# A change to a kernel

A Trainium2 kernel in Tile. Each change is traced through the code before it is run; then its result is given, and at the end why.

## The inputs

From the reference program:

~~~python
D_MODEL = 2048
BATCH = 1
SEQ = 256
DEPTH = 2
CHUNK = 64
N_META = 16
D_FF = 4 * D_MODEL
MIX_WIDTH = D_MODEL
POOL_WIDTH = MIX_WIDTH // 2
POOL_WINDOWS = (2, 4, 8, 16)
POOL_GROUP = POOL_WIDTH // len(POOL_WINDOWS)
SSM_WIDTH = MIX_WIDTH - POOL_WIDTH
SSM_GROUP_CH = 16
SSM_GROUPS = SSM_WIDTH // SSM_GROUP_CH
SSM_STATE = 64
DT_MIN = 0.001
DT_MAX = 0.1
HEAD_DIM = 128
N_HEADS = D_MODEL // HEAD_DIM
N_KV_HEADS = 4
KV_GROUP = N_HEADS // N_KV_HEADS
IDX_HEADS = 16
IDX_DIM = 64
ROPE_THETA = 500000.0
ROPE_FRAC = 4
TOPK_MAX = 256
Q_BLOCK = 128
EPS = 1e-6
N_EVEN = (DEPTH + 1) // 2
N_ODD = DEPTH // 2
Q_W = N_HEADS * HEAD_DIM
KV_W = N_KV_HEADS * HEAD_DIM
IQ_W = IDX_HEADS * IDX_DIM
C_IN_WIDTH = Q_W + 2 * KV_W + IQ_W + IDX_DIM + IDX_HEADS
kernel_name = 'hybrid_pool_s5_dsa_block'
_drawn_inputs = setup_inputs
def setup_inputs(seed: int = 0) -> dict:
    key = jax.random.key(seed)
    ks = jax.random.split(key, 24)
    f32 = jnp.float32
    def nrm(k, shape, s):
        return jax.random.normal(k, shape, f32) * s
    n_idx = jnp.arange(SSM_STATE, dtype=f32)
    return {
        'x': nrm(ks[0], (BATCH, SEQ, D_MODEL), 1.0),
        'meta': nrm(ks[1], (N_META, D_MODEL), 1.0),
        'norm_g': 1.0 + nrm(ks[2], (DEPTH, 4, D_MODEL), 0.02),
        'ab_w_in': nrm(ks[3], (N_EVEN, D_MODEL, MIX_WIDTH), D_MODEL ** -0.5),
        'pool_w': nrm(ks[4], (N_EVEN, len(POOL_WINDOWS), POOL_GROUP, POOL_GROUP), POOL_GROUP ** -0.5),
        'pool_scale': 1.0 + nrm(ks[5], (N_EVEN, POOL_WIDTH), 0.02),
        's5_lambda_re': -0.5 + nrm(ks[6], (N_EVEN, SSM_GROUPS, SSM_STATE), 0.01),
        's5_lambda_im': math.pi * n_idx + nrm(ks[7], (N_EVEN, SSM_GROUPS, SSM_STATE), 0.01),
        's5_log_dt': jax.random.uniform(ks[8], (N_EVEN, SSM_GROUPS), f32, math.log(DT_MIN), math.log(DT_MAX)),
        's5_b_re': nrm(ks[9], (N_EVEN, SSM_GROUPS, SSM_STATE, SSM_GROUP_CH), (2.0 * SSM_GROUP_CH) ** -0.5),
        's5_b_im': nrm(ks[10], (N_EVEN, SSM_GROUPS, SSM_STATE, SSM_GROUP_CH), (2.0 * SSM_GROUP_CH) ** -0.5),
        's5_c_re': nrm(ks[11], (N_EVEN, SSM_GROUPS, SSM_GROUP_CH, SSM_STATE), (2.0 * SSM_STATE) ** -0.5),
        's5_c_im': nrm(ks[12], (N_EVEN, SSM_GROUPS, SSM_GROUP_CH, SSM_STATE), (2.0 * SSM_STATE) ** -0.5),
        's5_d': nrm(ks[13], (N_EVEN, SSM_GROUPS, SSM_GROUP_CH), 1.0),
        's5_w_glu': nrm(ks[14], (N_EVEN, SSM_WIDTH, SSM_WIDTH), SSM_WIDTH ** -0.5),
        'ab_w_out': nrm(ks[15], (N_EVEN, MIX_WIDTH, D_MODEL), MIX_WIDTH ** -0.5),
        'c_w_in': nrm(ks[16], (N_ODD, D_MODEL, C_IN_WIDTH), D_MODEL ** -0.5),
        'c_w_out': nrm(ks[17], (N_ODD, Q_W, D_MODEL), Q_W ** -0.5),
        'mlp_w1': nrm(ks[18], (DEPTH, D_MODEL, D_FF), D_MODEL ** -0.5),
        'mlp_w2': nrm(ks[19], (DEPTH, D_FF, D_MODEL), D_FF ** -0.5),
    }
def setup_inputs(seed=0):
    import zlib
    import numpy as np
    out = dict(_drawn_inputs(seed))
    spreads = {}
    factors = {}
    for name, (base, spread) in spreads.items():
        noise = np.random.default_rng([zlib.crc32(name.encode()), seed]).standard_normal(out[name].shape)
        drawn = base * np.exp(spread * noise) if base else spread * noise
        out[name] = __import__('jax').numpy.asarray(drawn.astype(out[name].dtype))
    for name, factor in factors.items():
        out[name] = (out[name] * factor).astype(out[name].dtype)
    return out
~~~

## The kernel

This version passes the check below. Parts that the changes do not touch are left out, as marked.

~~~python
import math
from contextlib import ExitStack, nullcontext
import numpy as np
import concourse.bass as bass
import concourse.tile as tile
from concourse import mybir
F32 = mybir.dt.float32
F32R = mybir.dt.float32r
I32 = mybir.dt.int32
AF = mybir.ActivationFunctionType
ALU = mybir.AluOpType
AX = mybir.AxisListType.X
MULT, ADD, SUB, MAX = ALU.mult, ALU.add, ALU.subtract, ALU.max
T = 272
D = 2048
META = 16
CHUNK = 64
EPS = 1e-6
NCH = 16
WINDOWS = (2, 4, 8, 16)
L = 8
NK = T // L
NUNIT = 8
TOPK = 64
NH = 16
HD = 128
NEG = -3.0e38
MASKED = 1.0e30
MAGIC = 12582912.0
N_HALF = 684
def f32split(x, bits):
    m, e = math.frexp(x)
    return math.ldexp(math.floor(m * 2 ** bits) / 2 ** bits, e)
class Stream:
    def __init__(self, nc, tc, wall, raw, wp):
        self.nc, self.tc, self.wall, self.raw, self.wp, self.hold = nc, tc, wall, raw, wp, None
        self.plan = []
        self.last = None
        self.marks = []
    def slots(self, pool, bufs, first=True):
        x, y = [(pool, bufs)] * bufs, [(self.wp, 4)] * 4
        self.pools, self.start = x + y if first else y + x, len(self.plan)
    def mark(self, label):
        self.marks.append((label, self.last.ins.name))
    def next(self, what, size=1024, whole=False):
        nc, i = self.nc, len(self.plan)
        self.plan.append(what)
        src = self.raw.tile([128, 1024], F32, name="wraw")
        n = 256 if i == 0 else 1024
        for o in range(0, 1024, n):
            nc.sync.dma_start(out=src[:, o:o + n], in_=self.wall[i][:, o:o + n])
        if whole:
            return src
        if self.hold and i >= self.hold[0]:
            with self.tc.issue_after(self.hold[1]), self.tc.issue_after(self.hold[2]):
                return self.parts(i, src, size)
        return self.parts(i, src, size)
    def parts(self, i, src, size):
        nc = self.nc
        hl, bufs = self.pools[(i - self.start) % len(self.pools)]
        hi = hl.tile([128, 1024], F32R, name="whi", bufs=bufs)
        lo = hl.tile([128, 1024], F32R, name="wlo", bufs=bufs)
        n = 256 if i == 0 else size
        for o in range(0, size, n):
            x = slice(o, o + n)
            nc.scalar.activation(out=hi[:, x], in_=src[:, x], func=AF.Copy)
            nc.vector.tensor_tensor(out=lo[:, x], in0=src[:, x], in1=hi[:, x].bitcast(F32), op=SUB)
        return hi, lo
def build(ctx, nc, tc, A, out, dbg=None, stop=None):
    vec, act, pe, sp, pool = nc.vector, nc.scalar, nc.tensor, nc.sync, nc.gpsimd
    sq = nc.gpsimd
    dbg = dbg or (lambda name, ap: None)
    keep = ctx.enter_context(tc.tile_pool(name="keep", bufs=1))
    resid = ctx.enter_context(tc.tile_pool(name="resid", bufs=2))
    apool = ctx.enter_context(tc.tile_pool(name="apool", bufs=4))
    wr = ctx.enter_context(tc.tile_pool(name="wr", bufs=4))
    small = ctx.enter_context(tc.tile_pool(name="small", bufs=3))
    tmp = ctx.enter_context(tc.tile_pool(name="tmp", bufs=4))
    mm = ctx.enter_context(tc.tile_pool(name="mm", bufs=2, space=bass.MemoryType.PSUM))
    sd = ctx.enter_context(tc.tile_pool(name="sd", bufs=4, space=bass.MemoryType.PSUM))
    dram = ctx.enter_context(tc.tile_pool(name="dram", bufs=1, space=bass.MemoryType.DRAM))
    wp = ctx.enter_context(tc.tile_pool(name="wp", bufs=4))
    st = Stream(nc, tc, A["wall"], wr, wp)
    ones = keep.tile([128, 128], F32, name="ones")
    vec.memset(ones, 1.0)
    eps = keep.tile([128, 1], F32, name="eps")
    vec.memset(eps, EPS)
    act.activation(out=eps, in_=eps, func=AF.Copy)
    g_t = keep.tile([128, 2, 4, NCH], F32, name="g_t")
    act.dma_start(out=g_t, in_=A["gT"])
    h = [resid.tile([128, 8, T], F32, name="h") for _ in range(2)]
    def load_h(c, n=4, queue=sp):
        queue.dma_start(out=h[c // 8][:, c % 8:c % 8 + n, :], in_=A["hT"][:, c:c + n, :])
    load_h(0, 1)
    load_h(1, 1)
    load_h(2, 2, act)
    ident = keep.tile([128, 128], F32, name="ident")
    spare = keep.tile([128, 1], F32, name="spare")
    vec.memset(spare, 1.0)
    def hx(c, t0=0):
        return h[c // 8][:, c % 8, t0:]
    def hx2(c, k, t0=0):
        return h[c // 8][:, c % 8:c % 8 + k, t0:]
    def pt2():
        return mm.tile([128, 2, 512], F32, name="mm")
    def ps1():
        return sd.tile([128, 512], F32, name="sd")
    def busy(o, k, after=None):
        with tc.high_priority(600):
            for _ in range(k):
                with tc.issue_after(after) if after else nullcontext():
                    after = pe.matmul(out=o[:, 384:512], lhsT=ones, rhs=ones, start=True, stop=True, skip_group_check=True).ins
    class Pair:
        def __init__(self, wide):
            self.t = [pt2()] if wide else [ps1(), ps1()]
        def m(self, i):
            return self.t[0][:, i, :] if len(self.t) == 1 else self.t[i]
        def spans(self, n):
            if len(self.t) == 1:
                return [(0, 2, self.t[0][:, :, :n])]
            return [(i, 1, x[:, None, :n]) for i, x in enumerate(self.t)]
    def tt(out, in0, in1, op):
        return vec.tensor_tensor(out=out, in0=in0, in1=in1, op=op)
    def soon():
        return tc.high_priority(600)
    def stt(out, in0, scalar, in1, op0, op1):
        return vec.scalar_tensor_tensor(out=out, in0=in0, scalar=scalar, in1=in1, op0=op0, op1=op1)
    def tsc(out, in0, s1, s2, op0, op1=None):
        if op1 is None:
            vec.tensor_scalar(out=out, in0=in0, scalar1=s1, scalar2=None, op0=op0)
        else:
            vec.tensor_scalar(out=out, in0=in0, scalar1=s1, scalar2=s2, op0=op0, op1=op1)
    def copy(out, in_, scale=1.0):
        return act.activation(out=out, in_=in_, func=AF.Copy, scale=scale)
    def split(hi, lo, src):
        copy(hi, src)
        tt(lo, src, hi.bitcast(F32), SUB)
    def three(o, wh, wl, ah, al, first, last):
        pe.matmul(out=o, lhsT=wh, rhs=ah, start=first, stop=False)
        pe.matmul(out=o, lhsT=wh, rhs=al, start=False, stop=False)
        st.last = pe.matmul(out=o, lhsT=wl, rhs=ah, start=False, stop=last)
    def linear(name, groups, kcs, actf, n, row0=0, col0=0, before=None, mid=None, m_outer=False):
        pts = [Pair(i < 2 and not m_outer) for i in range(len(groups))]
        nq = len(kcs) // 4
        def product(pt, w, q, i, m):
            s = slice(i * 256 + m * 128, i * 256 + m * 128 + 128)
            three(pt.m(m)[:, :n], w[0][:, s], w[1][:, s], *actf(kcs[4 * q + i]),
                  q == 0 and i == 0, q == nq - 1 and i == 3)
        for q in range(nq):
            if before:
                before(q)
            for pt, g in zip(pts, groups):
                w = st.next((name, row0 + q * 512, 4, col0 + g * 256, 256))
                if mid and pt is pts[0]:
                    mid(q)
                for i, m in [(i, m) for m in range(2) for i in range(4)] if m_outer and q == nq - 1 else \
                        [(i, m) for i in range(4) for m in range(2)]:
                    product(pt, w, q, i, m)
        return pts
    class Sums:
        def __init__(self, n, late=2):
            self.n, self.late, self.squares = n, late, []
            self.acc = small.tile([128, T], F32, name="sqacc", bufs=2)
        def add(self, c, src):
            n = self.n
            if c == 0:
                act.activation(out=self.acc[:, :n], in_=src, func=AF.Square)
                return
            sq = tmp.tile([128, T], F32, name="sq", tag="t1", bufs=4)
            act.activation(out=sq[:, :n], in_=src, func=AF.Square)
            if c < NCH - self.late:
                tt(self.acc[:, :n], self.acc[:, :n], sq[:, :n], ADD)
            else:
                self.squares.append(sq)
        def totals(self, w, t0=0, runs=4):
            ps = ps1()
            parts = [self.acc] + self.squares
            for j, x in enumerate(parts):
                for i in range(runs):
                    self.end = pe.matmul(out=ps[:w, i:i + 1], lhsT=x[:, t0 + i * w:t0 + i * w + w], rhs=ones[:, 0:1],
                                         start=j == 0 and i == 0, stop=j == len(parts) - 1, skip_group_check=True)
            return ps
    def rstd_from(ps, w, n=4):
        v, s, r, t = (small.tile([128, 4], F32, name=x)[:w, :n] for x in ("nv", "ns", "nr", "nt"))
        act.activation(out=s, in_=ps[:w, :n], func=AF.Sqrt, bias=eps[:w], scale=1.0 / D)
        tsc(v, ps[:w, :n], 1.0 / D, EPS, MULT, ADD)
        vec.reciprocal(out=r, in_=s)
        stt(t, r, -0.5, r, MULT, MULT)
        tt(t, t, v, MULT)
        stt(r, t, 1.5, r, ADD, MULT)
        return r
    def root_table(last):
        with tc.issue_after(last.ins):
            act.activation(out=spare, in_=spare, func=AF.Sqrt)
    def bcast(r, w, ps=None):
        ps = ps or ps1()
        dg = tmp.tile([128, T], F32, name="dg", tag="t1", bufs=4)[:w, :4 * w]
        tt(dg.rearrange("p (i q) -> p i q", i=4), ident[:w, None, :w].to_broadcast([w, 4, w]),
           r[:, :, None].to_broadcast([w, 4, w]), MULT)
        bcast.last = pe.matmul(out=ps[:, :4 * w], lhsT=ones[:w, :], rhs=dg, start=True, stop=True, skip_group_check=True)
        return ps[:, :4 * w]
    def keep_bcast(r, w):
        o = small.tile([128, T], F32, name="rb", bufs=2)
        copy(o[:, :4 * w], bcast(r, w))
        return o
    def act_tiles():
        hi = [apool.tile([128, 8, T], F32R, name="a") for _ in range(2)]
        lo = [apool.tile([128, 8, T], F32R, name="a") for _ in range(2)]
        return hi, lo
    def acts(hl, t0=0, n=None):
        hi, lo = hl
        n = n or T - t0
        return lambda c: (hi[c // 8][:, c % 8, t0:t0 + n], lo[c // 8][:, c % 8, t0:t0 + n])
    def normed_split(layer, i, c, hl, t0=0):
        hi, lo = hl[0][c // 8][:, c % 8, t0:], hl[1][c // 8][:, c % 8, t0:]
        g = g_t[:, layer, i, c:c + 1]
        x = copy(hi, hx(c, t0), scale=g)
        stt(lo, hx(c, t0), g, hi.bitcast(F32), MULT, SUB)
        return x
    def residual(layer, i, mix, sums, t0, after):
# ... lines 221 to 229 left out
        kept = small.tile([128, T], F32, name="rb", bufs=2)[:, :n]
        def quarter(q):
            for c in (0, 1, 2) if q == 0 else (4 * q, 4 * q + 2):
# ... lines 233 to 236 left out
                t = tmp.tile([128, 2, T], F32, name="rt", tag="t2", bufs=4)[:, :k, :n]
# ... lines 238 to 244 left out
    def mlp(layer, a, t0, hpool, quarter):
# ... lines 246 to 248 left out
        sums = Sums(n, 0)
        facc = [resid.tile([128, 8, T], F32, name="acc") for _ in range(2)]
        def fx(c, k):
            return facc[c // 8][:, c % 8:c % 8 + k, :n]
        osums = Sums(n)
        w1, w2 = f"w1_{layer}", f"w2_{layer}"
        def squares(q):
            if q < 4:
                quarter(q)
            for c in range(max(0, 4 * q - 4), 4 * q):
                sums.add(c, hx(c, t0))
        for b in range(4):
            fh = [hpool.tile([128, 8, T], F32R, name="f") for _ in range(2)]
            fl = [hpool.tile([128, 8, T], F32R, name="f") for _ in range(2)]
            sets = [[0, 1, 2]] + [[g] for g in range(3, 8)] if b == 0 else [[g] for g in range(8)]
            for gs in sets:
                pts = linear(w1, gs, range(16), aget, n, col0=b * 2048, before=squares if r is None else None)
                raws = {}
                if r is None:
                    for g, pt in zip(gs, pts):
                        for m, k, x in pt.spans(n):
                            raws[g, m] = tmp.tile([128, 2, T], F32, name="rl", tag="t2", bufs=4)[:, :k, :n]
# ... lines 271 to 277 left out
                for g, pt in zip(gs, pts):
                    for m, k, x in pt.spans(n):
# ... lines 280 to 284 left out
                        else:
                            rl = tmp.tile([128, 2, T], F32, name="rl", tag="t2", bufs=4)[:, :k, :n]
# ... lines 287 to 310 left out
        return fx, osums
    def by_tokens(get, pts, name, row, col, qs, t_outer=False):
        ws = [st.next((name, row + 256 * q, 2, col, 512)) for q in qs]
        order = [(j, i, t) for j in range(len(qs)) for i in range(2) for t in range(2)]
        for j, i, t in sorted(order, key=lambda x: x[2]) if t_outer else order:
            (hi, lo), c = ws[j], 2 * qs[j] + i
            ah, al = get(c)
            s, w = slice(128 * t, 128 * t + 128), slice(512 * i, 512 * i + 512)
            three(pts[t], ah[:, s], al[:, s], hi[:, w], lo[:, w], c == 0, c == NCH - 1)
    def tail(b, fget, facc):
        f = [x.rearrange("p c t -> p (c t)")[:, :D] for x in facc]
        if b == 3:
            ht = [apool.tile([128, 8, T], F32, name="a").rearrange("p c t -> p (c t)")[:, :D] for _ in range(2)]
            gb = apool.tile([128, 8, T], F32, name="a").rearrange("p c t -> p (c t)")[:, :D]
# ... lines 325 to 331 left out
        ss = small.tile([128, 2, 4], F32, name="ss", bufs=1)
        for g in range(4):
# ... lines 334 to 341 left out
            for t in range(2):
# ... lines 343 to 347 left out
                if b == 3:
                    sq = tmp.tile([128, 2 * T], F32, name="sq", tag="t2", bufs=4)[:, :512]
                    act.activation(out=sq, in_=x, func=AF.Square, accum_out=ss[:, t, g:g + 1])
                    fg = tmp.tile([128, 2 * T], F32, name="fg", tag="t2", bufs=4)[:, :512] if end else x
# ... lines 352 to 354 left out
                if end:
                    r = rstd_from(ss[:, t, 3:4], 128, 1)
                    for o in range(0, D, 512):
                        y = slice(o, o + 512)
                        stt(f[t][:, y], fg if y == s else f[t][:, y], r, ht[t][:, y], MULT, ADD)
                        sp.dma_start(out=out[128 * t:128 * t + 128, y], in_=f[t][:, y])
    def mixer0(mx):
        a = act_tiles()
        aget = acts(a)
        kd = dram.tile([NUNIT, 128, 15 * 16], F32, name="kd")
        qd = dram.tile([NUNIT, 2, 64, 4, 2, 128], F32, name="qd")
        lam = mx.tile([128, 3, 32], F32, name="lam")
        U = mx.tile([128, 64, NK], F32, name="U")
        S = mx.tile([128, NK, 64], F32, name="S")
        un = resid.tile([128, 8, T], F32, name="acc")
        w = T // 4
        tags = {"q": 2, "w": 1, "p": 2, "m1": 2, "qq": 2, "ut": 2}
        same = {"qq": "m1", "qr": "q", "yt": "ut", "pwa": "q", "pwb": "w"}
        def st_tile(name):
            tag = same.get(name, name)
            return mx.tile([128, 4 * T if tag == "p" else 1024], F32, name=name, tag=tag, bufs=tags[tag])[:, :1024]
        sums0 = Sums(T, 0)
        def squares(q):
            for c in range(4 * q, 4 * q + 4):
                sums0.add(c, hx(c))
        def prepare(q):
            if q == 0:
                act.dma_start(out=lam, in_=A["lam"])
                sq.dma_start(out=ident, in_=A["ident"])
            for c in range(4 * q, 4 * q + 4):
                normed_split(0, 0, c, a)
            if q:
                squares(q - 1)
        def ahead(q):
            if q < 3:
                load_h(4 * q + 4)
        def u_out(gs, pts):
            for g, pt in zip(gs, pts):
                for m, k, x in pt.spans(T):
                    tt(un[:, 2 * g + m:2 * g + m + k, :], x, rb[:, None, :].to_broadcast([128, k, T]), MULT)
        def u_in(i):
            with soon():
                ut = st_tile("ut")[:NK].rearrange("p (g j c) -> p j g c", g=8, j=L)
                for x in range(2):
                    pa = ps1()
                    for j in range(4):
                        pe.transpose(pa[:NK, 128 * j:128 * j + 128], un[:, i, 4 * x + j::L], ident)
                    copy(ut[:, 4 * x:4 * x + 4], pa[:NK, :].rearrange("p (j g c) -> p j g c", j=4, g=8))
                ut = ut.rearrange("p j g c -> p g j c")
                pb = ps1()
                for g in range(8):
                    pe.transpose(pb[:, NK * g:NK * g + NK], ut[:, g].rearrange("p j c -> p (j c)"), ident[:NK, :NK])
                copy(U[:, 8 * i:8 * i + 8, :], pb[:, :8 * NK].rearrange("p (g k) -> p g k", k=NK))
        gs = [0, 1, 2]
        busy(ps1(), 14)
        pts = linear("ab_in", gs, range(16), aget, T, col0=1024, before=prepare, mid=ahead)
        with tc.high_priority(250):
            squares(3)
            rb = keep_bcast(rstd_from(sums0.totals(w), w), w)
        u_out(gs, pts)
        pw = ssm_powers(mx, lam, st_tile)
        work = ssm_tables(mx, pw, st_tile, u_in, U, S, kd, qd)
        count = [0]
        def fill(q):
            if count[0] % 3 == 0:
                next(work)
            count[0] += 1
        for g in (3,):
            u_out([g], linear("ab_in", [g], range(16), aget, T, col0=1024, before=fill))
        st.mark("in_ssm")
        up = resid.tile([128, 8, T], F32, name="acc")
        rc = mx.tile([128, 4, 16], F32, name="rc")
        sq.dma_start(out=rc, in_=A["rcount"])
        psc = mx.tile([128, 8], F32, name="psc")
        sq.dma_start(out=psc, in_=A["pscale"])
        def difference(g, win):
            u = up[:, 2 * g:2 * g + 2, :]
            cur, sh = u, 1
            while sh < win:
                nxt = tmp.tile([128, 2, T], F32, name="win", tag="t2", bufs=4)
                copy(nxt[:, :, :sh], cur[:, :, :sh])
                tt(nxt[:, :, sh:], cur[:, :, sh:], cur[:, :, :T - sh], ADD)
                cur, sh = nxt, sh * 2
            tt(cur[:, :, :16], cur[:, :, :16], rc[:, g:g + 1, :].to_broadcast([128, 2, 16]), MULT)
            stt(u[:, :, 16:], cur[:, :, 16:], 1.0 / win, u[:, :, 16:], MULT, SUB)
            tt(u[:, :, :16], cur[:, :, :16], u[:, :, :16], SUB)
# ... lines 441 to 445 left out
        yp = [apool.tile([128, 8, T], F32R, name="a") for _ in range(2)]
# ... lines 447 to 461 left out
        g2 = [mx.tile([128, 4 * T], F32, name=f"g2{i}", tag="p", bufs=2).rearrange("p (c t) -> p c t", c=4) for i in range(2)]
        gl = [apool.tile([128, 8, T], F32R, name="a") for _ in range(2)]
        mix = [resid.tile([128, 8, T], F32, name="acc") for _ in range(2)]
        yget = lambda c: (yp[0][:, c, :], yp[1][:, c, :])
        def rest():
            for _ in work:
                yield
            yield from y_out(mx, pw, st_tile, U, S, kd, qd, gl, g2)
        outs = rest()
        for g in range(8):
            pt, = linear("ab_out", [g], range(8), yget, T, before=lambda q: next(outs, None))
            copy(mix[g // 4][:, (2 * g) % 8:(2 * g) % 8 + 2, :], pt.t[0][:, :, :T])
        for _ in outs:
            pass
        st.mark("out1")
        ys = [apool.tile([128, 8, T], F32R, name="a") for _ in range(2)]
        gget = lambda c: (gl[0][:, c, :], gl[1][:, c, :])
        for gs in ([0, 1, 2], [3]):
            pts = linear("glu", gs, range(8), gget, T)
            for g, pt in zip(gs, pts):
                for m, k, x in pt.spans(T):
                    c = slice(2 * g + m, 2 * g + m + k)
                    w2 = tmp.tile([128, 2, T], F32, name="rl", tag="t2", bufs=4)[:, :k]
                    tanh = act.activation(out=w2, in_=x, func=AF.Tanh, scale=0.5)
                    stt(w2, w2, 1.0, g2[g // 2][:, c.start % 4:c.start % 4 + k, :], ADD, MULT)
                    hi, lo = (y[:, c, :] for y in ys)
                    copy(hi, w2, scale=0.25)
                    stt(lo, w2, 0.25, hi.bitcast(F32), MULT, SUB)
        dbg("ys_hi", ys[0].bitcast(F32))
        st.mark("glu")
        root_table(tanh)
        h[:] = [resid.tile([128, 8, T], F32, name="h") for _ in range(2)]
        for q in range(4):
            load_h(4 * q)
        sums = Sums(T)
# ... lines 497 to 506 left out
    def ssm_powers(mx, lam, st_tile):
        space = [st_tile("pwa"), st_tile("pwb")]
        n = [0]
        def t(dt=F32, w=32):
            if (n[0] % 1024) + w > 1024:
                n[0] += 1024 - n[0] % 1024
            x = space[n[0] // 1024][:, n[0] % 1024:n[0] % 1024 + w]
            n[0] += w
            return x.bitcast(dt) if dt != F32 else x
# ... lines 516 to 567 left out
        def floor_half(o, x):
            tsc(o, x, 0.5, -0.25, MULT, ADD)
            tsc(o, o, MAGIC, None, ADD)
            tsc(o, o, MAGIC, None, SUB)
# ... lines 572 to 598 left out
        vec.reciprocal(out=den, in_=den)
# ... lines 600 to 607 left out
        f1 = mx.tile([128, 32, 2], F32, name="f1")
        f2 = mx.tile([128, 32, 2], F32, name="f2")
# ... lines 610 to 632 left out
        ard = mx.tile([128, 32, 2, 9], F32, name="ard")
        aix = mx.tile([128, 32, 2, 9], F32, name="aix")
        for i in range(2):
            vec.tensor_copy(ard[:, :, i, :], pr)
        vec.tensor_copy(aix[:, :, 0, :], pi)
        tsc(aix[:, :, 1, :], pi, -1.0, None, MULT)
        return f1, f2, ard, aix
    def ssm_tables(mx, pw, st_tile, u_in, U, S, kd, qd):
        f1, f2, ard, aix = pw
        kp = [mx.tile([128, 15 * 16], F32, name=f"kp{i}") for i in range(2)]
        xb = [mx.tile([128, 8, 2, 16], F32, name=f"xb{i}") for i in range(2)]
        for i in range(2):
            pool.memset(kp[i][:, :112], 0.0)
            pool.memset(xb[i], 0.0)
        sh = [128, 8, 8, 16]
        dk = mx.tile([128, NUNIT, 16], F32, name="dk")
        sq.dma_start(out=dk, in_=A["dk"])
        vec.memset(S[:, 0, :], 0.0)
        def first(i):
            bc = mx.tile([128, 528], F32, name="bc", tag="bc", bufs=2)[:, :512].rearrange("p (x a c) -> p x a c", x=4, a=8)
            sp.dma_start(out=bc, in_=A["bc"][i])
            b, bs, c, cw = (bc[:, x] for x in range(4))
            f1u = f1[:, 4 * i:4 * i + 4, :].rearrange("p a r -> p (a r)")[:, :, None].to_broadcast([128, 8, 16])
            f2u = f2[:, 4 * i:4 * i + 4, :].rearrange("p a r -> p (a r)")[:, :, None].to_broadcast([128, 8, 16])
            x1 = mx.tile([128, 8, 16], F32, name="x1", bufs=2)
            x2 = mx.tile([128, 8, 16], F32, name="x2", bufs=2)
            tt(x1, b, f1u, MULT)
            tt(x2, bs, f2u, MULT)
            tt(x1, x1, x2, ADD)
            copy(x2.rearrange("p (a r) c -> p a r c", r=2), x1.rearrange("p (a r) c -> p a r c", r=2)[:, :, ::-1, :])
            ad = ard[:, 4 * i:4 * i + 4].rearrange("p a r m -> p (a r) m")
            ax = aix[:, 4 * i:4 * i + 4].rearrange("p a r m -> p (a r) m")
            qf, wf = st_tile("q"), st_tile("w")
            q, w = (x.rearrange("p (a j c) -> p a j c", a=8, j=8) for x in (qf, wf))
            s7 = [128, 8, 7, 16]
            copy(q[:, :, 0, :], c)
            tt(q[:, :, 1:], ad[:, :, 1:8, None].to_broadcast(s7), c[:, :, None, :].to_broadcast(s7), MULT)
            tt(w[:, :, 1:], ax[:, :, 1:8, None].to_broadcast(s7), cw[:, :, None, :].to_broadcast(s7), MULT)
            tt(q[:, :, 1:], q[:, :, 1:], w[:, :, 1:], SUB)
            with soon():
                for g in range(2):
                    copy(xb[i % 2][64 * g:64 * g + 64, :, g, :], x1[64 * g:64 * g + 64])
                pk = ps1()
                for a in range(4):
                    for ri in range(2):
                        x = 2 * a + ri
                        pe.matmul(out=pk[32 * a:32 * a + 32, :128], lhsT=xb[i % 2][:, x].rearrange("p g c -> p (g c)"),
                                  rhs=qf[:, 128 * x:128 * x + 128], start=ri == 0, stop=ri == 1)
                q4 = qf.rearrange("p (a r x) -> p a r x", a=4, r=2)
                for g in range(2):
                    for r in range(2):
                        sq.dma_start(out=qd[i, r, :, :, g, :], in_=q4[64 * g:64 * g + 64, :, r, :])
                k = kp[i % 2]
                tt(k[:, 112:128], pk[:, 0:16], dk[:, i, :], ADD)
                copy(k[:, 128:240], pk[:, 16:128])
                act.dma_start(out=kd[i], in_=k)
            return x1, x2, ad, ax
        def second(i, x1, x2, ad, ax):
            p, w = st_tile("p"), st_tile("w")
            p4, w4 = (x.rearrange("p (a j c) -> p a j c", a=8, j=8) for x in (p, w))
            tt(p4, ad[:, :, 8:0:-1][:, :, :, None].to_broadcast(sh), x1[:, :, None, :].to_broadcast(sh), MULT)
            tt(w4, ax[:, :, 8:0:-1][:, :, :, None].to_broadcast(sh), x2[:, :, None, :].to_broadcast(sh), MULT)
            tt(p, p, w, ADD)
            with soon():
                m1 = st_tile("m1")
                for x in range(2):
                    pm = ps1()
                    for y in range(4):
                        o = 512 * x + 128 * y
                        pe.transpose(pm[:, 128 * y:128 * y + 128], p[:, o:o + 128], ident)
                    copy(m1[:, 512 * x:512 * x + 512], pm)
                ps = ps1()
                for g in range(8):
                    for ri in range(2):
                        x = 2 * (g // 2) + ri
                        o = 64 * (g % 2)
                        pe.matmul(out=ps[o:o + 64, NK * x:NK * x + NK], lhsT=m1[:, 128 * x + o:128 * x + o + 64],
                                  rhs=U[:, 8 * i + g, :], start=True, stop=True)
                copy(S[:, 1:NK, 8 * i:8 * i + 8].rearrange("p k x -> p x k"),
                     ps[:, :8 * NK].rearrange("p (x k) -> p x k", k=NK)[:, :, :NK - 1])
        for i in range(NUNIT):
            x = first(i)
            yield
            u_in(i)
            second(i, *x)
            yield
    def y_out(mx, pw, st_tile, U, S, kd, qd, gl, g2):
        a8, x8 = pw[2][:, :, :, 8], pw[3][:, :, :, 8]
        qs = {}
        def load(i):
            qs[i] = st_tile("qr" if i % 2 else "qq")
            sq.dma_start(out=qs[i], in_=qd[i].rearrange("r n a g x -> (r n) (a g x)"))
        def toeplitz(p):
            tz = resid.tile([128, 8 * T], F32, name="tz", tag="h")[:, :2048].rearrange("p (u g x) -> p u g x", u=2, g=8)
            src = kd[2 * p:2 * p + 2].rearrange("u (g c) x -> c (u g) x", c=16)
            for j in range(L):
                sp.dma_start(out=tz[16 * j:16 * j + 16].rearrange("p u g x -> p (u g) x"),
                             in_=src[:, :, 112 - 16 * j:240 - 16 * j])
            return tz
        def turn(i):
            yt = st_tile("yt")[:NK].rearrange("p (j g c) -> p g j c", g=8, j=L)
            hb = mx.tile([128, 528], F32, name="hb", tag="bc", bufs=2)[:, :8 * NK].rearrange("p (a g k) -> p a g k", a=4, g=2)
            for g in range(2):
                for r in range(2):
                    (copy if g else vec.tensor_copy)(
                        hb[64 * r:64 * r + 64, :, g, :],
                        S[64 * g:64 * g + 64, :, 8 * i + r:8 * i + 8:2].rearrange("p k a -> p a k"))
            pc = [ps1(), ps1()]
            for g in range(8):
                o = pc[g // 4][:NK, 128 * (g % 4):128 * (g % 4) + 128]
                pe.matmul(out=o, lhsT=U[:, 8 * i + g, :], rhs=tz[i // 2][:, i % 2, g, :], start=True, stop=False)
                pe.matmul(out=o, lhsT=hb[:, g // 2, g % 2, :], rhs=qs[i][:, 128 * g:128 * g + 128],
                          start=False, stop=True)
            for g in range(2):
                copy(yt[:, 4 * g:4 * g + 4], pc[g][:NK, :].rearrange("p (a j c) -> p a j c", a=4, j=8))
            yt = yt.rearrange("p g j c -> p j g c")
            pd = ps1()
            for j in range(L):
                pe.transpose(pd[:, NK * j:NK * j + NK], yt[:, j].rearrange("p g c -> p (g c)"), ident[:NK, :NK])
            y = tmp.tile([128, T], F32, name="y", tag="t1", bufs=4)
            copy(y.rearrange("p (k j) -> p j k", j=L), pd[:, :T].rearrange("p (j k) -> p j k", j=L))
            w = tmp.tile([128, T], F32, name="w", tag="t1", bufs=4)
            act.activation(out=w, in_=y, func=AF.Square)
            tsc(w, w, 0.044715, 1.0, MULT, ADD)
            tt(w, w, y, MULT)
            act.activation(out=w, in_=w, func=AF.Tanh, scale=math.sqrt(2.0 / math.pi))
            z = g2[i // 4][:, i % 4, :]
            stt(z, w, 1.0, y, ADD, MULT)
            copy(gl[0][:, i, :], z, scale=0.5)
            stt(gl[1][:, i, :], z, 0.5, gl[0][:, i, :].bitcast(F32), MULT, SUB)
        for k in range(2, NK):
            hp = S[:, k - 1, :].rearrange("p (a r) -> p a r", r=2)
            hk = S[:, k, :].rearrange("p (a r) -> p a r", r=2)
            w1 = mx.tile([128, 32, 2], F32, name="w1", bufs=2)
            w2 = mx.tile([128, 32, 2], F32, name="w2", bufs=2)
            tt(w1, a8, hp, MULT)
            tt(w2, x8, hp[:, :, ::-1], MULT)
            tt(hk, hk, w1, ADD)
            tt(hk, hk, w2, ADD)
            if k == 16:
                for i in range(4):
                    load(i)
                tz = [toeplitz(p) for p in range(4)]
            if k % 4 == 0:
                yield
        yield
        for i in range(NUNIT):
            if i + 4 < NUNIT:
                load(i + 4)
            turn(i)
            yield
    def mixer1(a, at, quarter):
        aget = acts(a)
        scale = HD ** -0.5
        nkeys = (META + 128, T)
        first = (0, META + 128)
        gs = [0, 1, 2]
        sums = Sums(T, 0)
        def squares(q):
            if q < 4:
                quarter(q)
            for c in range(max(0, 4 * q - 4), 4 * q):
                sums.add(c, hx(c))
        pts = linear("c_in", gs, range(16), aget, T, col0=2048, before=squares)
# ... lines 797 to 802 left out
        rq = small.tile([128, 2], F32, name="rq", bufs=1)
        vec.tensor_copy(rq, rstd_from(sums.totals(128, META, 2), 128, 2))
        slot = resid.tile([128, 8 * T], F32, name="acc")
        K = slot[:, :4 * T].rearrange("p (h t) -> p h t", h=4)
        bias = slot[:, 4 * T:6 * T].rearrange("p (q t) -> p q t", q=2)
        KI = slot[:, 6 * T:7 * T]
        V = at.tile([128, 3, 512], F32, name="V")
        rk = at.tile([32, 4, T], F32, name="rk", tag="xs", bufs=2)
        sp.dma_start(out=rk, in_=A["rope_k"])
        rp = at.tile([128, 2, 2, 24], F32, name="rp")
        sp.dma_start(out=rp, in_=A["rope_q"])
        def kv_out(g, pt):
            for m, k, x in pt.spans(T):
# ... lines 816 to 819 left out
                vt = tmp.tile([128, 2, T], F32, name="vt", tag="t2", bufs=4)[:, :k]
# ... lines 821 to 840 left out
        sw = at.tile([32, 4, T], F32, name="sw", tag="xs", bufs=2)
        vec.stream_shuffle(out=sw, in_=K[0:32], mask=[(i + 16) % 32 for i in range(32)])
# ... lines 843 to 845 left out
        sk = at.tile([32, 4, T], F32, name="sk", tag="xs", bufs=2)[:, 0, :]
        vec.stream_shuffle(out=sk, in_=KI[0:32], mask=[(i + 8) % 16 if i < 16 else i for i in range(32)])
# ... lines 848 to 850 left out
        wi = small.tile([128, 2, 16], F32, name="wi", bufs=1)
        pw = ps1()
# ... lines 853 to 856 left out
        def queries(col, hd, r0, nh):
# ... lines 858 to 871 left out
            x = at.tile([128, 2, 512], F32, name="xs", tag="xs", bufs=2)
# ... lines 873 to 878 left out
            w = at.tile([128, 4, 2, nh, half], F32, name="rw", tag="rw")
# ... lines 880 to 886 left out
        QI = resid.tile([128, 8, T], F32, name="acc")
# ... lines 888 to 898 left out
        for hh in range(16):
            s = slice(64 * (hh % 2), 64 * (hh % 2) + 64)
            rl = tmp.tile([128, 2 * T], F32, name="rl", tag="t2", bufs=4)
# ... lines 902 to 913 left out
        mk = tmp.tile([128, 2, T], F32, name="mk", tag="t2", bufs=4)
        sp.dma_start(out=mk, in_=A["mask"])
        wk = tmp.tile([128, 2, T], F32, name="wk", tag="t2", bufs=4)
        for t in range(2):
# ... lines 918 to 921 left out
            for r in range(TOPK // 8):
                m8 = small.tile([128, 8], F32, name="m8", bufs=2)
# ... lines 924 to 928 left out
        ao = [[at.tile([128, 256], F32R, name=f"ao{y}", tag="ao", bufs=32) for y in range(2)] for _ in range(NH)]
        qts, lgs, pts = {}, {}, {}
        def project(g):
            for x in queries(512 * g, 128, 0, 4):
                yield
            for i in range(4):
                pq = ps1()
                for t in range(2):
                    pe.transpose(pq[:, 128 * t:128 * t + 128], x[:, t, 128 * i:128 * i + 128], ident)
                qt = at.tile([128, 256], F32, name="qt", bufs=5)
                copy(qt, pq[:, :256])
                qts[4 * g + i] = qt
        def weigh(hh):
            qt, kv = qts[hh], hh // 4
            lg = tmp.tile([128, 2, T], F32, name="lg", tag="t2", bufs=4)
            sm = small.tile([128, 2, 4], F32, name="sm")
# ... lines 945 to 958 left out
        def turned(hh):
            lg = lgs.pop(hh)
            p0 = tmp.tile([128, 384], F32, name="p0", tag="t2", bufs=4)
            p1 = at.tile([16, 128], F32, name="p1", bufs=3)
# ... lines 963 to 972 left out
        def attend(hh):
            (p0, p1), kv = pts.pop(hh), hh // 4
            po = ps1()
            o = slice(128 * kv, 128 * kv + 128)
            pe.matmul(out=po[:, 0:256], lhsT=V[:, 0, o], rhs=p0[:, 0:256], start=True, stop=False)
            pe.matmul(out=po[:, 128:256], lhsT=V[:, 1, o], rhs=p0[:, 256:384], start=False, stop=False)
            pe.matmul(out=po[:, 64:128], lhsT=V[:16, 1, o], rhs=p1[:, 0:64], start=False, stop=False)
            pe.matmul(out=po[:, 192:256], lhsT=V[:16, 2, o], rhs=p1[:, 64:128], start=False, stop=True)
            hi, lo = ao[hh]
            copy(hi, po[:, :256])
            tt(lo, po[:, :256], hi.bitcast(F32), SUB)
        pt, = linear("c_in", [3], range(16), aget, T, col0=2048)
        kv_out(3, pt)
        for _ in project(0):
# ... lines 987 to 1004 left out
        mix = [resid.tile([128, 8, T], F32, name="acc") for _ in range(2)]
        sums = Sums(256)
# ... lines 1007 to 1014 left out
    def to_next(layer, i, a, t0=0):
        return lambda c: normed_split(layer, i, c, a, t0)
    def scope(name, bufs):
        return tc.tile_pool(name=name, bufs=bufs, reuse_waits="tile")
    with scope("mx", 1) as mx:
        st.slots(mx, 0)
        mix, sums = mixer0(mx)
# ... lines 1022 to 1025 left out
        f, sums = mlp(0, a, 0, hp, quarter)
# ... lines 1027 to 1030 left out
        mix, sums = mixer1(a, at, quarter)
# ... lines 1032 to 1037 left out
def pair_layout(x):
    g, n = x.shape[:2]
    r = x.reshape((g // 2, 2 * n) + x.shape[2:])
    return np.moveaxis(r, 1, 0)
# ... lines 1042 to 1053 left out
    bc = np.stack([np.stack(v, 2) for v in ((br, bi), (bi, br), (cr, ci), (ci, cr))], 1)
    bc = bc.reshape(128, 4, NUNIT, 8, 16).transpose(2, 0, 1, 3, 4)
# ... lines 1056 to 1070 left out
    for half in (16, 8):
# ... lines 1072 to 1093 left out
def matrices(x):
    m = {"ab_in": x["ab_w_in"][0], "ab_out": x["ab_w_out"][0], "glu": x["s5_w_glu"][0],
         "pool": x["pool_w"][0].reshape(1024, 256), "c_in": x["c_w_in"][0], "c_out": x["c_w_out"][0]}
    for i in range(2):
        m[f"w1_{i}"] = x["mlp_w1"][i]
        m[f"w2_{i}"] = x["mlp_w2"][i]
    return m
def pack(plan, x):
    m = matrices(x)
    wall = np.zeros((len(plan), 128, 1024), np.float32)
    for i, (name, row, nk, col, nc) in enumerate(plan):
        w = m[name][row:row + 128 * nk, col:col + nc].reshape(nk, 128, nc)
        wall[i, :, :nk * nc] = w.transpose(1, 0, 2).reshape(128, nk * nc)
    return wall
def kernel(**inputs):
# ... lines 1109 to 1114 left out
    A = {k: nc.dram_tensor(k, v.shape, F32, kind="ExternalInput").ap() for k, v in arrays.items()}
    A["wall"] = nc.dram_tensor("wall", (N_HALF, 128, 1024), F32, kind="ExternalInput").ap()
    out = nc.dram_tensor("out", (T - META, D), F32, kind="ExternalOutput").ap()
# ... lines 1118 to 1124 left out
~~~

## The check

Each version is built for the chip and then run in the instruction-level simulator with its race detector on. The run must end, and the outputs must be finite and agree with the reference within bounds. A version can fail by a data race, a semaphore race, a deadlock, NaN or inf, wrong values, a read of memory that it has not written, or a refusal by the build. The simulator fills memory that was never written with NaN and refuses most reads of bytes that still belong to an earlier tile. Tile gives a tile its slot at its first write; tiles of one tag take their slots in the order in which the code first writes them, while other ready work may be reordered; a deadlock over slots is found when the kernel is built. The race detector takes semaphore waits and drains, with what follows from them, as order. Queue order serves between TensorE's matmuls and transposes, except in the row-tile case below; on another engine it does not order a compute instruction's write after an earlier compute instruction's read, whatever the distance. It also counts as data races, when nothing orders them, two engines on one PSUM bank and 32-partition quadrant, reads included; two matmuls from different row tiles of one tiling mode into one bank and quadrant; and two Pool instructions in which different Q7 cores both read or both write the same 16 partitions, the cores being counted from each operand's start partition. A wait on an engine's compute instruction covers its earlier compute instructions. Most reads of SBUF or PSUM bytes last written under another tensor's name are refused, padding included.

## Change 1, to the kernel above

~~~diff
--- before.py
+++ after.py
@@ -362,10 +362,13 @@
         a = act_tiles()
         aget = acts(a)
         kd = dram.tile([NUNIT, 128, 15 * 16], F32, name="kd")
-        qd = dram.tile([NUNIT, 2, 64, 4, 2, 128], F32, name="qd")
+        qd = dram.tile([NUNIT, 128, 1024], F32, name="qd")
         lam = mx.tile([128, 3, 32], F32, name="lam")
-        U = mx.tile([128, 64, NK], F32, name="U")
-        S = mx.tile([128, NK, 64], F32, name="S")
+        Uf = mx.tile([128, 64 * NK + 32], F32, name="U")
+        Sf = mx.tile([128, 64 * NK + 32], F32, name="S")
+        U, S = (x[:, :64 * NK].rearrange("p (x k) -> p x k", k=NK) for x in (Uf, Sf))
+        for x in (Uf, Sf):
+            pool.memset(x[:, 64 * NK:], 0.0)
         un = resid.tile([128, 8, T], F32, name="acc")
         w = T // 4
         tags = {"q": 2, "w": 1, "p": 2, "m1": 2, "qq": 2, "ut": 2}
@@ -413,7 +416,16 @@
             rb = keep_bcast(rstd_from(sums0.totals(w), w), w)
         u_out(gs, pts)
         pw = ssm_powers(mx, lam, st_tile)
-        work = ssm_tables(mx, pw, st_tile, u_in, U, S, kd, qd)
+        tz = []
+        def toeplitz():
+            p = len(tz)
+            t = resid.tile([128, 8 * T], F32, name="tz", tag="h")[:, :2048].rearrange("p (u g x) -> p u g x", u=2, g=8)
+            src = kd[2 * p:2 * p + 2].rearrange("u (g c) x -> c (u g) x", c=16)
+            for j in range(L):
+                sq.dma_start(out=t[16 * j:16 * j + 16].rearrange("p u g x -> p (u g) x"),
+                             in_=src[:, :, 112 - 16 * j:240 - 16 * j])
+            tz.append(t)
+        work = ssm_tables(mx, pw, st_tile, u_in, U, S, kd, qd, toeplitz)
         count = [0]
         def fill(q):
             if count[0] % 3 == 0:
@@ -466,7 +478,8 @@
         def rest():
             for _ in work:
                 yield
-            yield from y_out(mx, pw, st_tile, U, S, kd, qd, gl, g2)
+            yield from y_out(mx, pw, st_tile, Uf, Sf, S, toeplitz, tz, qd, gl, g2, turned)
+        turned = []
         outs = rest()
         for g in range(8):
             pt, = linear("ab_out", [g], range(8), yget, T, before=lambda q: next(outs, None))
@@ -477,7 +490,8 @@
         ys = [apool.tile([128, 8, T], F32R, name="a") for _ in range(2)]
         gget = lambda c: (gl[0][:, c, :], gl[1][:, c, :])
         for gs in ([0, 1, 2], [3]):
-            pts = linear("glu", gs, range(8), gget, T)
+            with tc.issue_after(turned[0]):
+                pts = linear("glu", gs, range(8), gget, T)
             for g, pt in zip(gs, pts):
                 for m, k, x in pt.spans(T):
                     c = slice(2 * g + m, 2 * g + m + k)
@@ -637,7 +651,7 @@
         vec.tensor_copy(aix[:, :, 0, :], pi)
         tsc(aix[:, :, 1, :], pi, -1.0, None, MULT)
         return f1, f2, ard, aix
-    def ssm_tables(mx, pw, st_tile, u_in, U, S, kd, qd):
+    def ssm_tables(mx, pw, st_tile, u_in, U, S, kd, qd, toeplitz):
         f1, f2, ard, aix = pw
         kp = [mx.tile([128, 15 * 16], F32, name=f"kp{i}") for i in range(2)]
         xb = [mx.tile([128, 8, 2, 16], F32, name=f"xb{i}") for i in range(2)]
@@ -647,7 +661,7 @@
         sh = [128, 8, 8, 16]
         dk = mx.tile([128, NUNIT, 16], F32, name="dk")
         sq.dma_start(out=dk, in_=A["dk"])
-        vec.memset(S[:, 0, :], 0.0)
+        vec.memset(S[:, :, 0], 0.0)
         def first(i):
             bc = mx.tile([128, 528], F32, name="bc", tag="bc", bufs=2)[:, :512].rearrange("p (x a c) -> p x a c", x=4, a=8)
             sp.dma_start(out=bc, in_=A["bc"][i])
@@ -678,10 +692,7 @@
                         x = 2 * a + ri
                         pe.matmul(out=pk[32 * a:32 * a + 32, :128], lhsT=xb[i % 2][:, x].rearrange("p g c -> p (g c)"),
                                   rhs=qf[:, 128 * x:128 * x + 128], start=ri == 0, stop=ri == 1)
-                q4 = qf.rearrange("p (a r x) -> p a r x", a=4, r=2)
-                for g in range(2):
-                    for r in range(2):
-                        sq.dma_start(out=qd[i, r, :, :, g, :], in_=q4[64 * g:64 * g + 64, :, r, :])
+                sq.dma_start(out=qd[i], in_=qf)
                 k = kp[i % 2]
                 tt(k[:, 112:128], pk[:, 0:16], dk[:, i, :], ADD)
                 copy(k[:, 128:240], pk[:, 16:128])
@@ -708,61 +719,71 @@
                         o = 64 * (g % 2)
                         pe.matmul(out=ps[o:o + 64, NK * x:NK * x + NK], lhsT=m1[:, 128 * x + o:128 * x + o + 64],
                                   rhs=U[:, 8 * i + g, :], start=True, stop=True)
-                copy(S[:, 1:NK, 8 * i:8 * i + 8].rearrange("p k x -> p x k"),
+                copy(S[:, 8 * i:8 * i + 8, 1:NK],
                      ps[:, :8 * NK].rearrange("p (x k) -> p x k", k=NK)[:, :, :NK - 1])
         for i in range(NUNIT):
             x = first(i)
             yield
             u_in(i)
             second(i, *x)
+            if i in (3, 5):
+                toeplitz()
             yield
-    def y_out(mx, pw, st_tile, U, S, kd, qd, gl, g2):
+    def y_out(mx, pw, st_tile, Uf, Sf, S, toeplitz, tz, qd, gl, g2, turned):
         a8, x8 = pw[2][:, :, :, 8], pw[3][:, :, :, 8]
         qs = {}
         def load(i):
             qs[i] = st_tile("qr" if i % 2 else "qq")
-            sq.dma_start(out=qs[i], in_=qd[i].rearrange("r n a g x -> (r n) (a g x)"))
-        def toeplitz(p):
-            tz = resid.tile([128, 8 * T], F32, name="tz", tag="h")[:, :2048].rearrange("p (u g x) -> p u g x", u=2, g=8)
-            src = kd[2 * p:2 * p + 2].rearrange("u (g c) x -> c (u g) x", c=16)
-            for j in range(L):
-                sp.dma_start(out=tz[16 * j:16 * j + 16].rearrange("p u g x -> p (u g) x"),
-                             in_=src[:, :, 112 - 16 * j:240 - 16 * j])
-            return tz
-        def turn(i):
-            yt = st_tile("yt")[:NK].rearrange("p (j g c) -> p g j c", g=8, j=L)
-            hb = mx.tile([128, 528], F32, name="hb", tag="bc", bufs=2)[:, :8 * NK].rearrange("p (a g k) -> p a g k", a=4, g=2)
-            for g in range(2):
+            sq.dma_start(out=qs[i], in_=qd[i])
+        def sums_of(p):
+            yt = st_tile("yt")
+            pc = [ps1(), ps1()]
+            def at(u, g):
+                return pc[g // 4][64 * u:64 * u + 64, 128 * (g % 4):128 * (g % 4) + 128]
+            for g in range(8):
+                for u in range(2):
+                    x = NK * (16 * p + 8 * u + g)
+                    pe.matmul(out=at(u, g), lhsT=Uf[:, x:x + 64], rhs=tz[p][:, u, g, :],
+                              start=g % 4 == 0, stop=False, skip_group_check=True)
+            for a in range(4):
                 for r in range(2):
-                    (copy if g else vec.tensor_copy)(
-                        hb[64 * r:64 * r + 64, :, g, :],
-                        S[64 * g:64 * g + 64, :, 8 * i + r:8 * i + 8:2].rearrange("p k a -> p a k"))
-            pc = [ps1(), ps1()]
-            for g in range(8):
-                o = pc[g // 4][:NK, 128 * (g % 4):128 * (g % 4) + 128]
-                pe.matmul(out=o, lhsT=U[:, 8 * i + g, :], rhs=tz[i // 2][:, i % 2, g, :], start=True, stop=False)
-                pe.matmul(out=o, lhsT=hb[:, g // 2, g % 2, :], rhs=qs[i][:, 128 * g:128 * g + 128],
-                          start=False, stop=True)
-            for g in range(2):
-                copy(yt[:, 4 * g:4 * g + 4], pc[g][:NK, :].rearrange("p (a j c) -> p a j c", a=4, j=8))
-            yt = yt.rearrange("p g j c -> p j g c")
-            pd = ps1()
-            for j in range(L):
-                pe.transpose(pd[:, NK * j:NK * j + NK], yt[:, j].rearrange("p g c -> p (g c)"), ident[:NK, :NK])
-            y = tmp.tile([128, T], F32, name="y", tag="t1", bufs=4)
-            copy(y.rearrange("p (k j) -> p j k", j=L), pd[:, :T].rearrange("p (j k) -> p j k", j=L))
-            w = tmp.tile([128, T], F32, name="w", tag="t1", bufs=4)
+                    for g in range(2):
+                        for u in range(2):
+                            half = slice(64 * g, 64 * g + 64)
+                            x = NK * (16 * p + 8 * u + 2 * a + r)
+                            last = pe.matmul(out=at(u, 2 * a + g), lhsT=Sf[half, x:x + 64],
+                                             rhs=qs[2 * p + u][half, 256 * a + 128 * r:256 * a + 128 * r + 128],
+                                             start=False, stop=r == 1, skip_group_check=True)
+            v = yt.rearrange("p (j g c) -> p g j c", g=8, j=L)
+            for x in range(2):
+                copy(v[:, 4 * x:4 * x + 4], pc[x].rearrange("p (a j c) -> p a j c", a=4, j=L))
+            return yt, last.ins
+        def turned_back(p, yt):
+            n = 64 + NK
+            y = tmp.tile([128, 2, T], F32, name="y", tag="t2", bufs=4)
+            for x in range(2):
+                pd = ps1()
+                for j in range(4):
+                    o = 128 * (4 * x + j)
+                    last = pe.transpose(pd[:, n * j:n * j + n], yt[:n, o:o + 128], ident[:n, :n])
+                for u in range(2):
+                    (copy if u else vec.tensor_copy)(
+                        y[:, u].rearrange("p (k j) -> p j k", j=L)[:, 4 * x:4 * x + 4, :],
+                        pd[:, :4 * n].rearrange("p (j k) -> p j k", k=n)[:, :, 64 * u:64 * u + NK])
+            w = tmp.tile([128, 2, T], F32, name="w", tag="t2", bufs=4)
             act.activation(out=w, in_=y, func=AF.Square)
             tsc(w, w, 0.044715, 1.0, MULT, ADD)
             tt(w, w, y, MULT)
             act.activation(out=w, in_=w, func=AF.Tanh, scale=math.sqrt(2.0 / math.pi))
-            z = g2[i // 4][:, i % 4, :]
+            i = 2 * p
+            z = g2[i // 4][:, i % 4:i % 4 + 2, :]
             stt(z, w, 1.0, y, ADD, MULT)
-            copy(gl[0][:, i, :], z, scale=0.5)
-            stt(gl[1][:, i, :], z, 0.5, gl[0][:, i, :].bitcast(F32), MULT, SUB)
+            copy(gl[0][:, i:i + 2, :], z, scale=0.5)
+            stt(gl[1][:, i:i + 2, :], z, 0.5, gl[0][:, i:i + 2, :].bitcast(F32), MULT, SUB)
+            return last.ins
         for k in range(2, NK):
-            hp = S[:, k - 1, :].rearrange("p (a r) -> p a r", r=2)
-            hk = S[:, k, :].rearrange("p (a r) -> p a r", r=2)
+            hp = S[:, :, k - 1].rearrange("p (a r) -> p a r", r=2)
+            hk = S[:, :, k].rearrange("p (a r) -> p a r", r=2)
             w1 = mx.tile([128, 32, 2], F32, name="w1", bufs=2)
             w2 = mx.tile([128, 32, 2], F32, name="w2", bufs=2)
             tt(w1, a8, hp, MULT)
@@ -772,15 +793,27 @@
             if k == 16:
                 for i in range(4):
                     load(i)
-                tz = [toeplitz(p) for p in range(4)]
+                for _ in range(2):
+                    toeplitz()
             if k % 4 == 0:
                 yield
         yield
-        for i in range(NUNIT):
-            if i + 4 < NUNIT:
-                load(i + 4)
-            turn(i)
-            yield
+        end, yts = None, []
+        for step in range(NUNIT // 2 + 1):
+            with soon():
+                if step < NUNIT // 2:
+                    if step + 2 < NUNIT // 2:
+                        load(2 * step + 4)
+                        load(2 * step + 5)
+                    with tc.issue_after(end) if end else nullcontext():
+                        yt, end = sums_of(step)
+                    yts.append(yt)
+                    yield
+                if step:
+                    with tc.issue_after(end):
+                        end = turned_back(step - 1, yts[step - 1])
+                    yield
+        turned.append(end)
     def mixer1(a, at, quarter):
         aget = acts(a)
         scale = HD ** -0.5
~~~

### Trace

1. The hunks in order.
- `qd` becomes [8,128,1024]. `Uf` and `Sf` are [128, 2176+32], with views `U`, `S` as (x, k). Pool memsets the 32 tail columns.
- `toeplitz` moves into `mixer0`, issues on `sq`, and uses `resid` tag "h" (bufs 2). It appends to `tz`.
- `y_out` gets new arguments and the list `turned`.
- The "glu" `linear` is wrapped in `issue_after(turned[0])`.
- `ssm_tables` takes `toeplitz`, and the S memset becomes `S[:, :, 0]`.
- `qf` goes to `qd[i]` in one DMA.
- The S copy follows the new layout. `toeplitz()` is called at i = 3 and 5.
- `turn` is replaced by `sums_of` (two `sd` banks, tag "ut") and `turned_back` (`sd`, tag "t2"). `hb` is removed.
- The recurrence is re-indexed, and two more `toeplitz()` calls come at k = 16.
- The final loop is pipelined over unit pairs, with `load` on tags "q" and "m1".

2. Do the 64-wide operands stay inside written bytes? NK = 34 and 64·34 = 2176. The last read of `Uf` has p=3, u=1, g=7, so x = 34·63 = 2142 and the end is 2206, within 2208. Columns 2176 to 2207 come from `pool.memset(x[:, 64 * NK:], 0.0)` under the same names. `Sf` has the same maximum (16·3+8+2·3+1 = 63). `S[:, :, 0]` is memset and `1:NK` is copied for all eight units. The two Pool memsets write different tiles on all 128 partitions from partition 0, so each core keeps its own 16 partitions. Every byte read has a writer.

3. Is `kd` complete when `toeplitz` reads it? The call at i=3 has p=0 and reads `kd[0:2]`. The call at i=5 has p=1 and reads `kd[2:4]`. Both come after `first(i)` has written those units. At k=16, p=2 and 3 read units 4 to 7, all written before `y_out` starts. Each DMA has 16 partitions × 16 rows = 256 runs of 512 bytes, and eight go out per call on the Pool queue, which is a modest descriptor count.

4. Does tag "h" deadlock? There are two slots, first held by `h[0]` and `h[1]`. Their printed readers end with `squares(3)`, before `ssm_powers`. Lines 441 to 445 and 447 to 461 of `mixer0` are left out and are not guessed at. `tz[0]` and `tz[1]` take the freed slots. `tz[2]` is traced at k=16 and needs `sums_of(0)` to finish. `sums_of(0)` needs `tz[0]`, `qs[0]`, `qs[1]` and S, none of which depends on `tz[2]`. The loads of `qs[0..3]` precede `tz[2]` in the code, and other ready work may be reordered. No cycle forms here.

5. Do the `qs` tags cycle? Tags "m1" and "q" have two slots each. Units 0 and 2 take "m1", and units 1 and 3 take "q". At step 0, `load(4)` and `load(5)` wait for the release of `qs[0]` and `qs[1]` by `sums_of(0)`. At step 1, `load(6)` and `load(7)` wait for `sums_of(1)`, which reads `qs[2]` and `qs[3]`. Each wait points to a reader that does not need the new tile.

6. Tag "ut" has two slots. The order is sums(0), sums(1), turned(0), sums(2), turned(1), sums(3), turned(2), turned(3). The `yt` of sums(2) needs turned(0) done, and it is traced earlier. For `sd` (four banks), `pc` takes two and `pd` one at a time, each released by its own copies. `turned[0]` exists because `for _ in outs: pass` exhausts the generator before "glu". The slot order closes.

7. Are the accumulation bits right? `at(u, g)` is bank g//4, partitions 64u to 64u+63, columns 128·(g%4). At g=0, u=0 `start=True` clears bank 0 on quadrants 0 and 1. At u=1 it clears quadrants 2 and 3. For g=1 to 3 `start` is false, the bits are clear and the columns are disjoint, so these overwrite. g=4 does the same for bank 1. The Trainium skill, "PSUM — Partial Sum Buffer", gives this idiom: one start per bank and quadrant, disjoint columns afterwards. The state matmuls then add onto set bits, which is the intended sum.

8. Is the arithmetic the same? The old code contracted over (r n) with `qs` columns (a g x). Now `qs` is `qf`, with partitions (g n) and columns (a r x). `rhs=qs[..][half, 256*a+128*r:+128]` pairs with `Sf[half]` at index 8·unit + 2a + r, summed over r into group 2a+g. This matches the old `hb` gather. Rows 34 to 63 of each half are finite junk.

9. Do the state matmuls share a bank across row tiles? `lhsT=Sf[half, x:x + 64]` has K=64 and M=64. For g=0 the operands start at partition 0, and for g=1 at partition 64. These are two row tiles of the 64×64 mode. For a=0, r=0 the issue order is:
- g=0, u=0: row 0, bank `pc[0]`, partitions 0–63, columns 0–127.
- g=0, u=1: row 0, `pc[0]`, partitions 64–127.
- g=1, u=0: row 64, `at(0, 1)` = `pc[0]`, partitions 0–63, columns 128–255.
- g=1, u=1: row 64, `pc[0]`, partitions 64–127.

The first and third matmuls write bank `pc[0]`, quadrants 0 and 1, from different row tiles. For a=1, groups 2 and 3 are again both in `pc[0]`. For a=2 and 3, groups 4 to 7 are all in `pc[1]`. The index `(2a+g)//4` never depends on g, so the two row tiles always land in the same bank.

10. What orders these pairs? Both are TensorE instructions traced into one PSUM tile, with no other engine's instruction between them. Tile gives two TensorE instructions queue order only. `issue_after(end)` adds an edge without sync to an earlier instruction, not a wait between these two. The Trainium skill, "PSUM — Partial Sum Buffer", states that different row tiles may not access one bank at once, that software must synchronise them, and that differing columns do not help. The check excludes row tiles from queue order and counts this pair as a data race. The removed `hb` copies had stacked both halves into K=128 operands, which kept the old matmuls in a single row tile. This race is present on every schedule, at the third state matmul of `sums_of(0)`.

11. Remaining places. In `turned_back`, n = 98 and 4·98 = 392 columns fit a bank. `yt[:98]` is fully written by the two copies. Columns 64u to 64u+33 pick the valid rows. VectorE and ScalarE both read one `pd` bank, and Tile serialises two engines on one bank within a tensor. `y` and `w` take two of the four "t2" slots. Space grows by 2·128 bytes per partition. These come after `sums_of(0)` in any case. Whether `issue_after` around "glu" disturbs weight streaming is not shown by the printed lines; its TensorE edge points backwards.

12. Weighing. Slots, bounds, written bytes and the arithmetic close. The build is expected to accept the kernel, with a small chance of a slot cycle through unseen lines. The first fault met is that of steps 9 and 10: matmuls from row tiles 0 and 64 into the same bank and quadrants of `pc[0]`, with queue order alone between them. The forecast is a data race in `sums_of(0)`.

Verdict before the run: it fails with a data race (chance of passing: 7 in 100).

### Result

The version failed with a data race.

~~~text
PsumBankConflict: PSUM bank conflict (core 0): PE WRITE(sd_2897) and the earlier PE WRITE(sd_2897) both use PSUM bank 6, partitions 0-31, and nothing orders them: the earlier instruction is PE instruction #1521 and engine PE is only synchronized with PE instructions through #1491. PSUM collision: two Tensor Engine matmuls from different row tiles (stationary operands at SBUF partitions 0 and 64, tiling mode 64x64) write the same PSUM bank quadrant (partitions 0-63 and 0-63) without ordering. The PE array runs different row tiles of one tiling mode concurrently; on trn2 this is NRT error 1004 (PSUM_COLLISION) at 4 or more fp32 columns per matmul and silently wrong sums at 1-2 columns.
Prior Instruction I-2915 :  PE Matmult wait:S[DVE_49]>=462 out=[dt.float32@sd_2897_set:[[512, 64], [1, 128]]] in=[dt.float32@qq_2641_set:[[1024, 64], [1, 128]], dt.float32@S_110_set:[[2208, 64], [1, 64]]] start_tensor_calc=False stop_tensor_calc=False tile_size=(64, 64) tile_position=(0, 0) 
Current Instruction I-2917 :  PE Matmult out=[dt.float32@sd_2897_set+128:[[512, 64], [1, 128]]] in=[dt.float32@qq_2641_set+65536:[[1024, 64], [1, 128]], dt.float32@S_110_set+141312:[[2208, 64], [1, 64]]] start_tensor_calc=False stop_tensor_calc=False tile_size=(64, 64) tile_position=(64, 0) 
~~~

## Trying a fix

Steps 9 and 10 found this fault. I-2915 and I-2917 are the g=0 and g=1 state matmuls at tile positions (0, 0) and (64, 0); `at` sends both to sd_2897, bank 6, 128 columns apart. A repair must give each row tile its own bank, hence choosing the bank by group parity.

~~~diff
--- before.py
+++ after.py
@@ -740,10 +740,10 @@
             pc = [ps1(), ps1()]
             def at(u, g):
-                return pc[g // 4][64 * u:64 * u + 64, 128 * (g % 4):128 * (g % 4) + 128]
+                return pc[g % 2][64 * u:64 * u + 64, 128 * (g // 2):128 * (g // 2) + 128]
             for g in range(8):
                 for u in range(2):
                     x = NK * (16 * p + 8 * u + g)
                     pe.matmul(out=at(u, g), lhsT=Uf[:, x:x + 64], rhs=tz[p][:, u, g, :],
-                              start=g % 4 == 0, stop=False, skip_group_check=True)
+                              start=g < 2, stop=False, skip_group_check=True)
             for a in range(4):
                 for r in range(2):
@@ -757,5 +757,5 @@
             v = yt.rearrange("p (j g c) -> p g j c", g=8, j=L)
             for x in range(2):
-                copy(v[:, 4 * x:4 * x + 4], pc[x].rearrange("p (a j c) -> p a j c", a=4, j=L))
+                copy(v[:, x::2], pc[x].rearrange("p (a j c) -> p a j c", a=4, j=L))
             return yt, last.ins
         def turned_back(p, yt):
~~~

Group 2a+g now lies in `pc[g]` at column 128a, so row tile 0 writes only `pc[0]` and row tile 64 only `pc[1]`. Groups 0 and 1 carry the start flags, one per bank and half, before any other write there. The copy through `v[:, x::2]` restores group order. Bank count and space stay the same. The remaining risk is a later fault in `turned_back` or the glu edge that this early stop hid; the traced layouts there close. Chance of passing: 83 in 100.

The patched version passed the check.

The patched version passed the check; it was not run on a chip. The run bears out the new bank choice together with the matching start flags and copy order, which no run tested apart. The patch cures the fault, adds no wait and keeps the whole change. "A repair must give each row tile its own bank" is too strict: a semaphore wait between matmuls of different row tiles, or K=128 operands as in the old code, would also remove this race. "row tile 0 writes only `pc[0]`" holds for the state matmuls alone: the K=128 Toeplitz matmuls start at partition 0 and write both banks.

## Why change 1 failed

The deciding rule is in the message and in the Trainium skill, "PSUM — Partial Sum Buffer": different row tiles may not use one bank at once, and software must keep them apart. The old `turn` stacked, for each g, the r=0 and r=1 columns of one half of S in `hb` and multiplied with K=128, in a single row tile. A chip would be harmed too: at 128 columns the same page gives error 1004.

The trace in hindsight. Steps 9 and 10 decided it. They named the first and third state matmuls, the pair in the message. Step 9's "never depends on g" holds for the inner g of 0 and 1. Steps 2, 7 and 11 recount correctly: 2142, 2206, 2208, 98, 392.

One sentence of step 10 is false in a detail: the removed `hb` copies did not stack both halves of S.

Step 4 left open the left-out lines of `mixer0`, which may read `h`, and step 11 left `issue_after` around "glu" open. The build accepted the kernel, so no slot cycle exists. The patched version keeps those lines and passed, which settles both doubts and step 8's arithmetic in the simulator. The trace named no second fault, and none showed.

To carry over. When matmuls of one tiling mode use different row tiles, as here with operands that start at partitions 0 and 64, compute the PSUM bank index for each row tile: outputs on the same quadrants need different banks, or a wait or an explicit drain between them, since queue order does not separate row tiles.
